# A change to a kernel

A Trainium2 kernel in Tile. Each change is traced through the code before it is run; then its result is given, and at the end why.

## The inputs

From the reference program:

~~~python
D_MODEL = 1024
BATCH = 1
SEQ = 256
DEPTH = 1
DEC_BATCH = 1
DEC_SEQ = 512
PAST_LEN = 128
PLE_DIM = 256
N_ATTN_HEADS = 8
ATTN_HEAD_DIM = 64
ATTN_WIDTH = N_ATTN_HEADS * ATTN_HEAD_DIM
DILATED_PATTERNS = ((128, 1), (512, 4), (2048, 16))
REL_BUCKETS = 32
REL_MAX_DISTANCE = 1024
SSD_HEADS = 8
SSD_HEAD_DIM = 64
SSD_INNER = SSD_HEADS * SSD_HEAD_DIM
SSD_GROUPS = 2
SSD_STATE = 128
SSD_CONV = 5
SSD_CHUNK = 128
CONV_DIM = SSD_INNER + 2 * SSD_GROUPS * SSD_STATE
MIX_WIDTH = ATTN_WIDTH + SSD_INNER
IN_PROJ = 3 * ATTN_WIDTH + SSD_INNER + CONV_DIM + 2 * SSD_HEADS
PROJ_SPLITS = (ATTN_WIDTH, 2 * ATTN_WIDTH, 3 * ATTN_WIDTH, 3 * ATTN_WIDTH + SSD_INNER, 3 * ATTN_WIDTH + SSD_INNER + CONV_DIM)
N_EXPERTS = 16
EXPERT_FF = 2816
CAPACITY_FACTOR = 2
EPS = 1e-6
kernel_name = 'hybrid_dilated_ssd_expert_choice_encoder'
_drawn_inputs = setup_inputs
def setup_inputs(seed: int = 0) -> dict:
    key = jax.random.key(seed)
    ks = jax.random.split(key, 24)
    f32 = jnp.float32
    nrm = lambda k, shape, scale: jax.random.normal(k, shape, f32) * scale
    gain = lambda k, shape: 1.0 + 0.05 * jax.random.normal(k, shape, f32)
    dt0 = jnp.exp(jax.random.uniform(ks[10], (DEPTH, 2, SSD_HEADS), f32, math.log(1e-3), math.log(1e-1)))
    return {
        'x_prompt': nrm(ks[0], (BATCH, SEQ, D_MODEL), 1.0),
        'x_sample': nrm(ks[1], (DEC_BATCH, DEC_SEQ, D_MODEL), 1.0),
        'p_prompt': nrm(ks[2], (DEPTH, BATCH, SEQ, PLE_DIM), 1.0),
        'p_sample': nrm(ks[3], (DEPTH, DEC_BATCH, DEC_SEQ, PLE_DIM), 1.0),
        'rel_bias': nrm(ks[4], (REL_BUCKETS, N_ATTN_HEADS), 0.2),
        'g_mix': gain(ks[5], (DEPTH, D_MODEL)),
        'w_in': nrm(ks[6], (DEPTH, D_MODEL, IN_PROJ), D_MODEL ** -0.5),
        'conv_w': nrm(ks[7], (DEPTH, SSD_CONV, CONV_DIM), SSD_CONV ** -0.5),
        'conv_b': nrm(ks[8], (DEPTH, CONV_DIM), 0.02),
        'dt_bias': dt0 + jnp.log(-jnp.expm1(-dt0)),
        'a_log': jnp.log(jax.random.uniform(ks[9], (DEPTH, 2, SSD_HEADS), f32, 1.0, 16.0)),
        'd_skip': gain(ks[11], (DEPTH, SSD_HEADS)),
        'g_ssd': gain(ks[12], (DEPTH, SSD_INNER)),
        'w_out': nrm(ks[13], (DEPTH, MIX_WIDTH, D_MODEL), MIX_WIDTH ** -0.5),
        'g_ffn': gain(ks[14], (DEPTH, D_MODEL)),
        'w_router': nrm(ks[15], (DEPTH, D_MODEL, N_EXPERTS), D_MODEL ** -0.5),
        'w_gate': nrm(ks[16], (DEPTH, N_EXPERTS, D_MODEL, EXPERT_FF), D_MODEL ** -0.5),
        'w_up': nrm(ks[17], (DEPTH, N_EXPERTS, D_MODEL, EXPERT_FF), D_MODEL ** -0.5),
        'w_down': nrm(ks[18], (DEPTH, N_EXPERTS, EXPERT_FF, D_MODEL), EXPERT_FF ** -0.5),
        'g_pg': gain(ks[19], (DEPTH, D_MODEL)),
        'w_pg': nrm(ks[20], (DEPTH, D_MODEL, D_MODEL), D_MODEL ** -0.5),
        'w_ple': nrm(ks[21], (DEPTH, PLE_DIM, D_MODEL), PLE_DIM ** -0.5),
        'g_ple': gain(ks[22], (DEPTH, D_MODEL)),
        'g_final': gain(ks[23], (D_MODEL,)),
    }
def setup_inputs(seed=0):
    import zlib
    import numpy as np
    out = dict(_drawn_inputs(seed))
    spreads = {}
    factors = {'rel_bias': 3.078, 'd_skip': 2.88, 'g_pg': 7.25, 'g_ple': 2.845, 'conv_b': 3.048}
    for name, (base, spread) in spreads.items():
        noise = np.random.default_rng([zlib.crc32(name.encode()), seed]).standard_normal(out[name].shape)
        drawn = base * np.exp(spread * noise) if base else spread * noise
        out[name] = __import__('jax').numpy.asarray(drawn.astype(out[name].dtype))
    for name, factor in factors.items():
        out[name] = (out[name] * factor).astype(out[name].dtype)
    return out
~~~

## The kernel

This version passes the check below. Parts that the changes do not touch are left out, as marked.

~~~python
import math
from contextlib import ExitStack
import numpy as np
import concourse.bass as bass
import concourse.tile as tile
# ... lines 6 to 11 stand in the diff
AF = mybir.ActivationFunctionType
ALU = mybir.AluOpType
AX = mybir.AxisListType
PSUM = bass.MemoryType.PSUM
DRAM = bass.MemoryType.DRAM
P = 128
D = 1024
KD = D // P
NT = 6
T = NT * P
GROUPS = ((2, 4), (0, 2))
H = 8
HD = 64
W = 512
FF = 2816
NE = 16
NC_E = FF // 256
CAPS = (64, 32)
NS = 96
PLE = 256
# ... lines 32 to 34 left out
class Group:
    def __init__(self, i):
        self.i = i
        self.t0, self.nt = GROUPS[i]
        self.n = self.nt * P
# ... lines 40 to 74 stand in the diff
        while self.n_split < self.n_use + n and self.split():
            pass
# ... lines 77 to 87 stand in the diff
                 g_final, c_masks, c_table, c_rows, y_prompt, y_sample):
    nc, E = tc.nc, mybir.EngineType
    S, Q = Group(0), Group(1)
    def rows(prompt, sample, t):
        return prompt[t * P:(t + 1) * P, :] if t < 2 else sample[(t - 2) * P:(t - 1) * P, :]
    x_rows = lambda t: rows(x_prompt[0], x_sample[0], t)
    p_rows = lambda t: rows(p_prompt[0, 0], p_sample[0, 0], t)
    y_rows = lambda t: rows(y_prompt[0], y_sample[0], t)
    def row_bcast(v, n):
        return bass.AP(tensor=v.tensor, offset=v.offset, ap=[[0, P], [1, n]])
    def pool(name, side):
# ... lines 99 to 125 stand in the diff
    def bank(tag, bufs):
        return psum.tile([P, 512], F32, tag=tag, bufs=bufs, name=tag)
    pA = lambda: bank("pA", 2)
    pB = lambda: bank("pB", 3)
    pT = lambda: bank("pT", 2)
    pO = lambda: bank("pO", 1)
    masks = cpool.tile([P, 6, P], F32, name="masks")
    ident, u_le, u_ge, m_gt, m_lt, ones = (masks[:, i, :] for i in range(6))
    mhalf = cpool.tile([P, 2], F32, name="mhalf")
    rowc = cpool.tile([64, 18], F32, name="rowc")
    feat = cpool.tile([P, 48], F32, name="feat")
    dtb = cpool.tile([P, 2 * H], F32, name="dtb")
    a_neg = cpool.tile([P, 2 * H], F32, name="a_neg")
    dsk = cpool.tile([P, H], F32, name="dsk")
    wr = cpool.tile([P, KD, NE], F32, name="wr")
    gate_s = cpool.tile([NS, NE], F32, name="gate_s")
    idx_i = cpool.tile([NS, NE], I32, name="idx_i")
    tbl = dram.tile([H, 1024], F32, name="tbl")
# ... lines 144 to 150 stand in the diff
        nc.tensor.matmul(out, lhsT=sh, rhs=ml, start=False, stop=False)
        nc.tensor.matmul(out, lhsT=sl, rhs=mh, start=False, stop=last)
    def rstd_of(p, ss, n, width):
        r = p.tile([P, n], F32, tag="rstd", bufs=3, name="rstd")
        nc.vector.tensor_scalar(r, ss, 1.0 / width, EPS, op0=ALU.mult, op1=ALU.add)
        nc.gpsimd.tensor_tensor(r, r, mhalf[:, :n], op=ALU.pow)
        return r
    def sumsq(p, src, scr):
# ... lines 159 to 166 stand in the diff
    def split_to(hi, lo, src):
        nc.scalar.activation(hi, src, AF.Copy)
        nc.vector.tensor_tensor(lo, src, hi, op=ALU.subtract)
    def heads(ap):
        return ap.rearrange("p (h e) -> p h e", e=HD)
    def bc(ap, n):
        return ap.unsqueeze(2).to_broadcast([ap.shape[0], ap.shape[1], n])
    pending, later = [], []
    def flush():
        due = pending + later
        pending.clear()
        later.clear()
        for f in due:
            g = f()
            if g:
                later.append(g)
    def drive(dense, side, per, keep=3):
        due = 0.0
        for unit, evac in dense:
            flush()
            due += per
            while due >= 1.0:
                due -= 1.0
                next(side, None)
            unit()
            pending.append(evac)
            ws.ahead(keep)
    def urgent(gen, offset=2000):
        while True:
            with tc.high_priority(offset=offset):
                if next(gen, gen) is gen:
                    return
            yield
    def chain(*gens):
        for gn in gens:
            yield from gn
    def beside(*gens):
        gens = list(gens)
        while gens:
            for gn in gens[:]:
                if next(gn, gens) is gens:
                    gens.remove(gn)
            yield
# ... lines 210 to 216 left out
        st, tok = {}, slice(0, g.n)
        for u, (m, n) in enumerate(m_list):
            res = {}
            def unit(u=u, m=m, n=n, res=res):
                if u == 0:
                    st["i"], st["w"] = ws.get()
                wh, wl = st["w"]
                res["o"] = o = pA()[:n, :g.n]
                for k in range(KD):
                    mm3(o, (wh[:, k, m:m + n], wl[:, k, m:m + n]), g.hk(k, tok), k == 0, k == KD - 1)
                if u == len(m_list) - 1:
                    ws.free(st["i"])
            yield unit, lambda res=res, m=m: evac(m, res["o"])
    def tok_units(g, evac):
        st = {}
        for t in range(g.nt):
            res = {}
            def unit(t=t, res=res):
                if t == 0:
                    st["i"], st["w"] = ws.get()
                wh, wl = st["w"]
                res["o"] = o = pA()[:, :256]
                for k in range(KD):
                    mm3(o, g.hk(k, slice(t * P, (t + 1) * P)), (wh[:, k, :], wl[:, k, :]), k == 0, k == KD - 1)
                if t == g.nt - 1:
                    ws.free(st["i"])
            yield unit, lambda res=res, t=t: evac(t, res["o"])
    two = [(0, P), (P, P)]
# ... lines 245 to 274 left out
    def units_z(g, func):
        for c in range(2):
            yield from tok_units(g, lambda t, o, c=c: (nc.scalar.activation(
                g.zs[:, t, c * 256:(c + 1) * 256], o, func), None)[1])
    def units_q(g):
        for c in range(2):
            yield from feat_units(g, two, lambda m, o, c=c: (nc.vector.tensor_scalar(
                g.qT[:, 2 * c + m // P, :], o, HD ** -0.5, None, op0=ALU.mult), None)[1])
    def units_k(g):
        for c in range(2):
            yield from feat_units(g, two, lambda m, o, c=c: (nc.scalar.activation(
                g.kT[:, 2 * c + m // P, :], o, AF.Copy), None)[1])
    def units_v(g):
        for c in range(2):
            yield from tok_units(g, lambda t, o, c=c: (nc.scalar.activation(
                g.v[:, t, c * 256:(c + 1) * 256], o, AF.Copy), None)[1])
    def steps_of_dt(g, q2):
        nt = g.nt
# ... lines 293 to 296 left out
        nc.scalar.activation(u, u, AF.Exp, scale=-1.0)
# ... lines 298 to 313 left out
    def ssd(g, q2):
        nt, n = g.nt, g.n
# ... lines 316 to 342 left out
        sums = q2.tile([P, 3, nt, 2 * H], F32, name="sums")
# ... lines 344 to 355 left out
        xm = q2.tile([P, n], F32, tag="ad", bufs=1, name="xmv")[:64]
# ... lines 357 to 370 left out
        rts = {}
# ... lines 372 to 374 left out
                r = q2.tile([64, 4, P], F32R, tag="rt", bufs=4 if nt > 2 else 2, name="rt")
# ... lines 376 to 417 left out
        for j in range(2 * nt + 4):
# ... lines 419 to 474 left out
            if k == 1 and 0 <= tp_ < nt:
# ... lines 476 to 478 left out
                for kk in range(2):
                    nc.scalar.activation(tmp[:, kk * 256:(kk + 1) * 256], y[:, kk * 256:(kk + 1) * 256], AF.Square,
                                         accum_out=ss[:, kk:kk + 1])
                r = rstd_of(q2, ss, 2, 256)
                for kk in range(2):
                    s_ = slice(kk * 256, (kk + 1) * 256)
# ... lines 485 to 487 left out
    def attn(g, q2, look):
        nt, n, depth = g.nt, g.n, 2 * look + 2
# ... lines 490 to 492 left out
        def stack(i, j):
# ... lines 494 to 501 left out
            nc.scalar.activation(k1[own], g.kT[own, i, :], AF.Copy)
            nc.scalar.activation(qs[own], g.qT[own, i, :], AF.Copy)
            nc.gpsimd.tensor_tensor(k2[own], g.kT[own, i, :], k1[own], op=ALU.subtract)
            nc.gpsimd.tensor_tensor(ql[own], g.qT[own, i, :], qs[own], op=ALU.subtract)
# ... lines 506 to 508 left out
            st8[i, j] = qs, k1, k2, s
        for i in range(look):
            for j in range(2):
# ... lines 512 to 518 stand in the diff
            if s < len(slots):
                i, t = slots[s]
                for j in range(2):
                    qs, k1, k2, _ = st8[i, j]
                    p = pB()
                    nc.tensor.matmul(p[:, :n], lhsT=qs[:, t * P:(t + 1) * P], rhs=k1, start=True, stop=False)
                    nc.tensor.matmul(p[:, :n], lhsT=qs[:, t * P:(t + 1) * P], rhs=k2, start=False, stop=True)
                    pl.append(p)
            pp = []
            if 0 <= s - 2 < len(slots):
                for j in range(2):
                    p = pT()
                    for k in range(nt):
                        nc.tensor.transpose(p[:, k * P:(k + 1) * P], lgs[s - 2][j][:, k * P:(k + 1) * P], ident)
                    pp.append(p[:, :n].rearrange("p (j q) -> p j q", j=nt))
            if 0 <= s - 3 < len(slots):
# ... lines 535 to 552 stand in the diff
                    nc.vector.tensor_scalar(st[:, 1:2], st[:, 0:1], -1.0, None, op0=ALU.mult)
                    nc.scalar.activation(lg, lg, AF.Exp, bias=st[:, 1:2], accum_out=st[:, 2:3])
                    lgs[s].append(lg)
                    sts.append(st)
            if pp:
# ... lines 558 to 616 stand in the diff
        for k in range(KD):
# ... lines 618 to 659 stand in the diff
        def load(t):
            pes[t] = pw.tile([P, PLE], F32, tag="pe", bufs=2, name="pe")
# ... lines 662 to 678 stand in the diff
                if c == 0 and t + 1 < NT:
                    turn(t + 1)
# ... lines 681 to 694 stand in the diff
    hqs = pool("hqs", "right")
    qtmp = pool("qtmp", "left")
    tp = pool("setup", "left")
    ht = [hts.tile([P, KD, S.n], F32R, name=f"h{i}") for i in range(2)]
    hq = [hqs.tile([P, KD, Q.n], F32R, name=f"hq{i}") for i in range(2)]
# ... lines 700 to 706 stand in the diff
    Q.zs = qtmp.tile([P, Q.nt, W], F32, name="zsq")
    Q.dtr = qtmp.tile([P, Q.nt, 2 * H], F32, name="dtrq")
    Q.xp = [qtmp.tile([P, Q.n + 4], F32, name=f"xpq{b}") for b in range(2)]
    Q.dtraw = qtmp.tile([16, Q.n], F32, name="dtrawq")
    gm = nrm.tile([P, D], F32, name="gm")
    def load_x(t):
        xt = nrm.tile([P, D], F32, tag="xt", bufs=2, name="xt")
        nc.sync.dma_start(xt, x_rows(t))
        return xt
    def norm_x(xt):
        norm(xt, gm, nrm.tile([P, D], F32, tag="scr", bufs=1, name="scr"))
    mview = c_masks.rearrange("p (m s) -> p m s", m=6)
    xq = [load_x(Q.t0)]
# ... lines 720 to 727 stand in the diff
    nc.scalar.activation(warm, mhalf, AF.Square)
    def setup():
        fr = tp.tile([48, P], F32, name="fr")
        gf = tp.tile([KD, P], F32, name="gf")
# ... lines 732 to 736 left out
        nc.sync.dma_start(dtb, row_bcast(dt_bias[0].rearrange("a h -> (a h)"), 2 * H))
# ... lines 738 to 756 left out
        for c0, n in ((0, 512), (512, 511)):
# ... lines 758 to 766 left out
    def norm_s():
        for t in range(S.nt):
            xt = load_x(S.t0 + t)
# ... lines 770 to 775 left out
    prep = setup()
    next(prep)
    for t in range(2):
        norm_x(xq[t])
        turn_in(Q, t, xq[t], 0)
        turn_in(Q, t, xq[t], 4)
    ws.ahead(1)
    next(prep)
    drive(units_xbc(Q, False), beside(prep, steps_of_dt(Q, qtmp)), 1)
    tp.release()
    x_s = norm_s()
    drive(units_z(Q, AF.Silu), beside(skews(), x_s), 2)
# ... lines 788 to 794 stand in the diff
    flush()
    p2.release()
    qtmp.release()
    hqs.release()
    nrm.release()
# ... lines 800 to 805 stand in the diff
    S.dtr = sbc.tile([P, S.nt, 2 * H], F32, name="dtr")
    S.xp = [xps.tile([P, S.n + 4], F32, name=f"xp{b}") for b in range(2)]
    S.dtraw = xps.tile([16, S.n], F32, name="dtraw")
    p2 = pool("attq", "right")
# ... lines 810 to 816 stand in the diff
    flush()
    for j in range(4):
        for t_ in (S.xsT, S.bcT):
            nc.scalar.activation(t_[:, j], t_[:, j], AF.Silu)
    p2.release()
    xps.release()
    qkvq.release()
    sst = pool("ssdt", "left")
# ... lines 825 to 831 stand in the diff
        flush()
    flush()
    sst.release()
# ... lines 835 to 1017 stand in the diff
    l, s = i[:, None], i[None, :]
    m = np.stack([l == s, l <= s, l >= s, l > s, l < s, np.ones((P, P), bool)], axis=1)
    return np.ascontiguousarray(m.reshape(P, 6 * P).astype(np.float32))
def _rows():
# ... lines 1022 to 1024 left out
    return np.ascontiguousarray(np.concatenate([var[:, None], 1.0 - var[:, None], sel], axis=1))
# ... lines 1026 to 1041 left out
def kernel(**inputs):
# ... lines 1043 to 1048 left out
    for name, a in given:
        arrays[f"in_{name}"] = a
        args.append(nc.dram_tensor(f"in_{name}", a.shape, mybir.dt.from_np(a.dtype), kind="ExternalInput").ap())
    for i, (shape, dtype) in enumerate(_OUTS):
        args.append(nc.dram_tensor(f"out_{i}", shape, mybir.dt.from_np(np.dtype(dtype)), kind="ExternalOutput").ap())
# ... lines 1054 to 1057 left out
~~~

## The check

Each version is built for the chip and then run in the instruction-level simulator with its race detector on. The run must end, and the outputs must be finite and agree with the reference within bounds. A version can fail by a data race, a semaphore race, a deadlock, NaN or inf, wrong values, a read of memory that it has not written, or a refusal by the build. The simulator fills memory that was never written with NaN and refuses most reads of bytes that still belong to an earlier tile. Tile gives a tile its slot at its first write; tiles of one tag take their slots in the order in which the code first writes them, while other ready work may be reordered; a deadlock over slots is found when the kernel is built.

## Change 1, to the kernel above

~~~diff
--- before.py
+++ after.py
@@ -6,6 +6,7 @@
 from concourse import mybir
 from concourse._compat import with_exitstack
 F32 = mybir.dt.float32
+BF16 = mybir.dt.bfloat16
 F32R = mybir.dt.float32r
 I32 = mybir.dt.int32
 U32 = mybir.dt.uint32
@@ -40,35 +41,47 @@
 class Stream:
     def __init__(self, nc, items):
         self.nc, self.items = nc, items
-        self.raw_free, self.hl_free, self.raw, self.hl = [], [], {}, {}
+        self.free_raw, self.free_pairs, self.raw, self.hl = [], [], {}, {}
         self.n_dma = self.n_split = self.n_use = 0
-    def add_raw(self, pool, tags):
-        self.raw_free += [(pool, t) for t in tags]
+        self.retired, self.joining = None, (None, [])
+    def add(self, pool, n_raw, n_pairs=0):
+        self.free_raw += [(pool, f"r{i}") for i in range(n_raw)]
+        self.free_pairs += [((pool, f"h{i}"), (pool, f"l{i}")) for i in range(n_pairs)]
         self.pump()
-    def add_hl(self, pool, tags):
-        self.hl_free += [(pool, t) for t in tags]
+    def join(self, pool):
+        self.joining = pool, []
+    def retire(self, pool):
+        self.free_raw = [s for s in self.free_raw if s[0] is not pool]
+        self.retired = pool
+    def tile(self, slot, i, dtype):
+        k, n = self.items[i][1:]
+        t = slot[0].tile([P, 2048], dtype, tag=slot[1], bufs=1, name="ws")
+        return t[:, :k * n].rearrange("p (k n) -> p k n", k=k)
     def pump(self):
-        while self.raw_free and self.n_dma < len(self.items):
-            pool, tag = self.raw_free.pop(0)
-            src, k, n = self.items[self.n_dma]
-            r = pool.tile([P, 2048], F32, tag=tag, bufs=1, name="raw")
-            r = r[:, :k * n].rearrange("p (k n) -> p k n", k=k)
-            self.nc.sync.dma_start(r, src)
-            self.raw[self.n_dma] = r, (pool, tag)
+        while self.free_raw and self.n_dma < len(self.items):
+            s = self.free_raw.pop(0)
+            t = self.tile(s, self.n_dma, F32)
+            self.nc.sync.dma_start(t, self.items[self.n_dma][0])
+            self.raw[self.n_dma] = t, s
             self.n_dma += 1
     def split(self):
-        if self.n_split >= self.n_dma or not self.hl_free:
+        i = self.n_split
+        if i >= self.n_dma or not self.free_pairs:
             return False
-        r, slot = self.raw.pop(self.n_split)
-        k, n = r.shape[1], r.shape[2]
-        pool, tag = self.hl_free.pop(0)
-        hi, lo = (pool.tile([P, 2048], F32R, tag=tag + x, bufs=1, name="w" + x)[:, :k * n].rearrange(
-            "p (k n) -> p k n", k=k) for x in "hl")
-        self.nc.scalar.activation(hi, r, AF.Copy)
-        self.nc.vector.tensor_tensor(lo, r, hi, op=ALU.subtract)
-        self.hl[self.n_split] = (hi, lo), (pool, tag)
+        pair = self.free_pairs.pop(0)
+        hi, lo = (self.tile(s, i, F32R) for s in pair)
+        raw, s = self.raw.pop(i)
+        self.nc.scalar.activation(hi, raw, AF.Copy)
+        self.nc.vector.tensor_tensor(lo, raw, hi, op=ALU.subtract)
+        self.hl[i] = (hi, lo), pair
         self.n_split += 1
-        self.raw_free.append(slot)
+        if s[0] is self.joining[0]:
+            self.joining[1].append(s)
+            if len(self.joining[1]) == 2:
+                self.free_pairs.append(tuple(self.joining[1]))
+                self.joining = None, []
+        elif s[0] is not self.retired:
+            self.free_raw.append(s)
         self.pump()
         return True
     def ahead(self, n):
@@ -77,11 +90,11 @@
     def get(self):
         while self.n_split <= self.n_use:
             if not self.split():
-                raise ValueError("no buffer for the next weights")
+                raise ValueError("no slot for the next weights")
         self.n_use += 1
         return self.n_use - 1, self.hl[self.n_use - 1][0]
     def free(self, i):
-        self.hl_free.append(self.hl.pop(i)[1])
+        self.free_pairs.append(self.hl.pop(i)[1])
 @with_exitstack
 def block_kernel(ctx, tc, x_prompt, x_sample, p_prompt, p_sample, rel_bias, g_mix, w_in, conv_w, conv_b, dt_bias,
                  a_log, d_skip, g_ssd, w_out, g_ffn, w_router, w_gate, w_up, w_down, g_pg, w_pg, w_ple, g_ple,
@@ -99,27 +112,33 @@
         return tc.alloc_tile_pool(name=name, bufs=1, side=side, reuse_waits="tile")
     def cols(w, c0, n):
         return w[:, c0:c0 + n].rearrange("(k p) c -> p k c", p=P), w.shape[0] // P, n
+    def halves(w, c0, n):
+        k = 2048 // n
+        return [cols(w[r:r + k * P, :], c0, n) for r in range(0, w.shape[0], k * P)]
     proj_xbc = [cols(w_in[0], 2048 + 256 * c, 256) for c in range(4)]
     proj_xbc.insert(1, cols(w_in[0], 3072, 16))
     proj_z = [cols(w_in[0], 1536 + 256 * c, 256) for c in range(2)]
     proj_q, proj_k, proj_v = ([cols(w_in[0], 512 * j + 256 * c, 256) for c in range(2)] for j in range(3))
-    proj_o = [cols(w_out[0], 256 * c, 256) for c in range(4)]
-    items = 2 * (proj_xbc + proj_z + proj_v + proj_q + proj_k) + 2 * proj_o
-    items.append((w_ple[0].rearrange("(k p) c -> p k c", p=P), 2, D))
-    steps = [(e, c) for e in range(NE) for c in range(NC_E)]
-    DLAG = 2
-    for i in range(len(steps) + DLAG):
+    proj_o = [cols(w_out[0][r:r + 512, :], 512 * c, 512) for r in (512, 0) for c in range(2)]
+    items = 2 * (proj_xbc + proj_z + proj_v + proj_q + proj_k) + proj_o
+    cuts = [(f, min(512, FF - f)) for f in range(0, FF, 512)]
+    steps = [(e, f, n) for e in range(NE) for f, n in cuts]
+    PLE_AT = 44
+    for i in range(len(steps) + 1):
+        if i == PLE_AT:
+            items.append((w_ple[0].rearrange("(k p) c -> p k c", p=P), 2, D))
         if i < len(steps):
-            e, c = steps[i]
-            items += [cols(w_gate[0, e], 256 * c, 256), cols(w_up[0, e], 256 * c, 256)]
-        if i >= DLAG:
-            e, c = steps[i - DLAG]
-            items.append((w_down[0, e, 256 * c:256 * (c + 1), :].rearrange("(j p) d -> p j d", p=P), 2, D))
-    items += [cols(w_pg[0], 256 * c, 256) for c in range(4)]
+            e, f, n = steps[i]
+            items += halves(w_gate[0, e], f, n) + halves(w_up[0, e], f, n)
+        if i >= 1:
+            e, f, n = steps[i - 1]
+            items += [(w_down[0, e, r:r + 256, :].rearrange("(j p) d -> p j d", p=P), 2, D)
+                      for r in range(f, f + n, 256)]
+    items += halves(w_pg[0], 0, 512) + halves(w_pg[0], 512, 512)
     ws = Stream(nc, items)
     cpool = pool("consts", "left")
-    raw_a = pool("raw_a", "left")
-    hl_1 = pool("hl_1", "left")
+    w_a = pool("w_a", "left")
+    mxa = pool("mxa", "left")
     mxs = pool("mxs", "left")
     dram = ctx.enter_context(tc.tile_pool(name="dram", bufs=1, space=DRAM))
     psum = ctx.enter_context(tc.tile_pool(name="psum", bufs=1, space=PSUM))
@@ -144,7 +163,6 @@
     tbl_rep = dram.tile([H, P, 1024], F32, name="tbl_rep")
     hn_d = dram.tile([T, D], F32, name="hn_d")
     acc_d = dram.tile([T, D], F32, name="acc_d")
-    e_d = dram.tile([T, D], F32, name="e_d")
     def mm3(out, st, mv, first, last):
         (sh, sl), (mh, ml) = st, mv
         nc.tensor.matmul(out, lhsT=sh, rhs=mh, start=first, stop=False)
@@ -159,8 +177,8 @@
         ss = p.tile([P, 1], F32, tag="ss", bufs=3, name="ss")
         nc.scalar.activation(scr, src, AF.Square, accum_out=ss)
         return ss
-    def transposes(src, k0, k, n=P):
-        p = pT()
+    def transposes(src, k0, k, n=P, bank=None):
+        p = (bank or pT)()
         for j in range(k):
             nc.tensor.transpose(p[:, j * n:(j + 1) * n], src[:, (k0 + j) * P:(k0 + j + 1) * P], ident[:n, :n])
         return p[:, :k * n].rearrange("p (j q) -> p j q", j=k)
@@ -512,7 +530,7 @@
                 stack(i, j)
                 yield
         slots = [(i, t) for i in range(4) for t in range(nt)]
-        lgs, pts = {}, {}
+        lgs, pts, st_of = {}, {}, {}
         po = None
         for s in range(len(slots) + 3):
             pl = []
@@ -535,18 +553,17 @@
                 ia, ta = slots[s - 3]
                 if ta == 0:
                     po = pO()
-                for k in range(nt):
-                    for j in range(2):
-                        h = 2 * ia + j
-                        nc.tensor.matmul(po[j * HD:(j + 1) * HD, ta * P:(ta + 1) * P],
-                                         lhsT=g.v[:, k, h * HD:(h + 1) * HD], rhs=pts[s - 3][j][:, k, :],
-                                         start=k == 0, stop=k == nt - 1, skip_group_check=True)
+                for j in range(2):
+                    h, c = 2 * ia + j, ta * P + j * HD
+                    for k in range(nt):
+                        nc.tensor.matmul(po[:, c:c + HD], lhsT=pts[s - 3][j][:, k, :],
+                                         rhs=g.v[:, k, h * HD:(h + 1) * HD], start=k == 0, stop=k == nt - 1)
             sts = []
             if pl:
                 lgs[s] = []
                 for j in range(2):
                     lg = g.lg[s % 3][:, j, :]
-                    st = q2.tile([P, 4], F32, tag="st", bufs=4, name="st")
+                    st = q2.tile([P, 4], F32, tag="st", bufs=10, name="st")
                     u0 = 384 - P * t - u_0
                     nc.vector.tensor_tensor_reduce(lg, pl[j][:, :n], st8[i, j][3][:, u0:u0 + n], 1.0, NEG,
                                                    op0=ALU.add, op1=ALU.max, accum_out=st[:, 0:1])
@@ -558,59 +575,60 @@
                 pts[s - 2] = [g.pt[:, 2 * (s % 2) + j].rearrange("p (k q) -> p k q", k=nt) for j in range(2)]
                 nc.scalar.activation(pts[s - 2][0], pp[0], AF.Copy)
                 nc.vector.tensor_copy(pts[s - 2][1], pp[1])
-            for j, st in enumerate(sts):
-                nc.vector.reciprocal(st[:, 3:4], st[:, 2:3])
-                nc.vector.tensor_scalar(lgs[s][j], lgs[s][j], st[:, 3:4], None, op0=ALU.mult)
-            if 0 <= s - 3 < len(slots) and ta == nt - 1:
-                nc.scalar.activation(g.qT[:, ia, :], po[:, :n], AF.Copy)
+            st_of[s] = sts
+            if 0 <= s - 3 < len(slots):
+                for j, st in enumerate(st_of[s - 3]):
+                    h, c = 2 * ia + j, ta * P + j * HD
+                    nc.vector.reciprocal(st[:, 3:4], st[:, 2:3])
+                    nc.vector.tensor_scalar(g.om[ta][:, h * HD:(h + 1) * HD], po[:, c:c + HD], st[:, 3:4], None,
+                                            op0=ALU.mult)
             if s < len(slots) and i + look < 4 and t < 2:
                 stack(i + look, t)
             yield
-    def units_out(g, order, last):
+    def units_out(part, order, mp):
         wo, tiles = {}, {}
-        def prep(t):
-            tok = slice(t * P, (t + 1) * P)
-            mh = wk.tile([P, KD, P], F32R, tag="mh", bufs=2, name="mh")
-            ml = wk.tile([P, KD, P], F32R, tag="ml", bufs=2, name="ml")
-            for k0, src in ((4, g.xsT[:, :, tok]), (0, g.qT[:, :, tok])):
-                split_to(mh[:, k0:k0 + 4, :], ml[:, k0:k0 + 4, :], src)
-            xm = wk.tile([P, D], F32, tag="xm", bufs=2, name="xm")
-            nc.sync.dma_start(xm, x_rows(g.t0 + t))
-            tiles[t] = mh, ml, xm
-        prep(0)
-        for t, c in order:
-            if t not in tiles:
-                prep(t)
-            mh, ml, xm = tiles[t]
+        def prep(g, t):
+            if (g.i, t) not in tiles:
+                src = g.xsT[:, :, t * P:(t + 1) * P] if part else transposes(g.om[t], 0, 4)
+                tiles[g.i, t] = [mp.tile([P, 4, P], F32R, tag="m" + x, bufs=2, name="m" + x) for x in "hl"]
+                split_to(*tiles[g.i, t], src)
+        prep(*order[0][:2])
+        for u, (g, t, c) in enumerate(order):
             res = {}
-            def unit(t=t, c=c, mh=mh, ml=ml, res=res):
+            def unit(g=g, t=t, c=c, u=u, res=res):
+                prep(g, t)
                 if c not in wo:
                     wo[c] = ws.get()
+                mh, ml = tiles[g.i, t]
                 wh, wl = wo[c][1]
                 res["p"] = p = pA()
-                for k in range(KD):
-                    mm3(p[:, :256], (mh[:, k, :], ml[:, k, :]), (wh[:, k, :], wl[:, k, :]), k == 0, k == KD - 1)
-                if t == last:
+                for k in range(4):
+                    mm3(p, (mh[:, k, :], ml[:, k, :]), (wh[:, k, :], wl[:, k, :]), k == 0, k == 3)
+                if all(x[2] != c for x in order[u + 1:]):
                     ws.free(wo[c][0])
-            def evac(c=c, xm=xm, res=res):
-                s_ = slice(c * 256, (c + 1) * 256)
-                with tc.high_priority(offset=200):
-                    nc.vector.tensor_tensor(xm[:, s_], xm[:, s_], res["p"][:, :256], op=ALU.add)
+                for x in order[u + 1:u + 3]:
+                    if (x[0].i, x[1]) not in tiles:
+                        prep(*x[:2])
+                        break
+            def evac(g=g, t=t, c=c, u=u, res=res):
+                s_ = slice(c * 512, (c + 1) * 512)
+                xm = g.xm[t]
+                nc.vector.tensor_tensor(xm[:, s_], xm[:, s_], res["p"], op=ALU.add)
+                if part == 0 and all(x[:2] != (g, t) for x in order[u + 1:]):
+                    to_route.append(router(g, t, xm))
             yield unit, evac
-            if c == 2 and t + 1 < g.nt and t + 1 not in tiles:
-                prep(t + 1)
-            if c == 3:
-                g.rt.append(router(g, wk, t, xm))
-    def router(g, wk, t, xm):
+    to_route, route_act = [], []
+    def router(g, t, xm):
         row = slice((g.t0 + t) * P, (g.t0 + t + 1) * P)
-        hn = wk.tile([P, D], F32, tag="hn", bufs=1, name="hn")
+        hn = fin.tile([P, D], F32, tag="hn", bufs=2, name="hn")
         r = rstd_of(wk, sumsq(wk, xm, hn), 1, D)
-        xT = wk.tile([P, KD, P], F32, tag="xT", bufs=1, name="xT")
+        xT = fin.tile([P, KD, P], F32, tag="xT", bufs=2, name="xT")
         nc.sync.dma_start(acc_d[row, :], xm)
         for k0 in (0, 4):
             src = transposes(xm, k0, 4)
             nc.scalar.activation(xT[:, k0:k0 + 4, :], src, AF.Copy)
-        nc.vector.scalar_tensor_tensor(hn, xm, r, g.gff, op0=ALU.mult, op1=ALU.mult)
+        nc.gpsimd.tensor_tensor(hn, xm, gff, op=ALU.mult)
+        nc.scalar.activation(hn, hn, AF.Copy, scale=r)
         nc.sync.dma_start(hn_d[row, :], hn)
         yield
         pr = pB()
@@ -618,42 +636,36 @@
             nc.tensor.matmul(pr[:, :NE], lhsT=xT[:, k, :], rhs=wr[:, k, :], start=k == 0, stop=k == KD - 1)
         st = wk.tile([P, 4], F32, tag="st3", bufs=2, name="st3")
         af = wk.tile([P, NE], F32, tag="af", bufs=2, name="af")
-        nc.vector.tensor_scalar(af, pr[:, :NE], r, None, op0=ALU.mult)
-        nc.vector.tensor_reduce(st[:, 0:1], af, axis=AX.X, op=ALU.max)
-        nc.vector.tensor_scalar(st[:, 1:2], st[:, 0:1], -1.0, None, op0=ALU.mult)
-        g.last_act = nc.scalar.activation(af, af, AF.Exp, bias=st[:, 1:2], accum_out=st[:, 2:3])
+        nc.vector.tensor_reduce(st[:, 0:1], pr[:, :NE], axis=AX.X, op=ALU.max)
+        nc.vector.tensor_scalar(st[:, 1:2], st[:, 0:1], r, -1.0, op0=ALU.mult, op1=ALU.mult)
+        route_act.append(nc.scalar.activation(af, pr[:, :NE], AF.Exp, bias=st[:, 1:2], scale=r, accum_out=st[:, 2:3]))
         nc.vector.reciprocal(st[:, 3:4], st[:, 2:3])
         nc.vector.tensor_scalar(af, af, st[:, 3:4], None, op0=ALU.mult)
         yield
-        p = pO() if g is S else pT()
+        p = pO()
         nc.tensor.transpose(p[:NE, :P], af, ident)
-        g.last_dve = nc.vector.tensor_copy(g.aff[:, t * P:(t + 1) * P], p[:NE, :P])
-        yield
-    def routers(g):
+        nc.vector.tensor_copy(affs[0][g.row:g.row + NE, t * P:(t + 1) * P], p[:NE, :P])
+        g.routed += 1
+        yield
+    def routers():
         while True:
-            if g.rt:
-                cur = g.rt.pop(0)
-                yield from cur
+            if to_route:
+                yield from to_route.pop(0)
             else:
                 yield
-    def top_k(g):
-        cap = CAPS[g.i]
-        s0 = sum(CAPS[:g.i])
-        for r8 in range(s0, s0 + cap, 8):
-            s_ = slice(r8, r8 + 8)
-            nc.vector.max(vals[:, s_], g.aff)
-            nc.vector.max_index(idx_u[:, s_], vals[:, s_], g.aff)
-            if r8 + 8 < s0 + cap:
-                nc.vector.match_replace(g.aff, vals[:, s_], g.aff, -1.0)
-            yield
-        s_ = slice(s0, s0 + cap)
-        g.last_dve = nc.vector.tensor_copy(idx_f[:, s_], idx_u[:, s_])
-        if g.t0:
-            nc.vector.tensor_scalar(idx_f[:, s_], idx_f[:, s_], float(g.t0 * P), None, op0=ALU.add)
-        yield
+    def after(g, gen):
+        while g.routed < g.nt:
+            yield
+        yield from gen
+    def top_k(r):
+        n = NE if r < FIRST_Q else 32 + NE
+        s_, a, b = slice(8 * r, 8 * r + 8), affs[r % 2][:n], affs[(r + 1) % 2][:n]
+        nc.vector.max(vals[:n, s_], a)
+        if r < ROUNDS - 1:
+            nc.vector.match_replace(b, vals[:n, s_], a, -1.0)
+        nc.vector.max_index(idx_u[:n, s_], vals[:n, s_], a)
     def ple():
-        pw = pool("ple", "right")
-        gpl = pw.tile([P, D], F32, name="gpl")
+        gpl = xms.tile([P, D], F32, tag="x5", bufs=1, name="gpl")
         nc.sync.dma_start(gpl, row_bcast(g_ple[0], D))
         wi, wp = ws.get()
         pes, pts = {}, {}
@@ -662,17 +674,17 @@
             nc.sync.dma_start(pes[t], p_rows(t))
         def turn(t):
             peh, pel = (pw.tile([P, 2, P], F32R, tag="pe" + x, bufs=2, name="pe" + x) for x in "hl")
-            split_to(peh, pel, transposes(pes[t], 0, 2))
+            split_to(peh, pel, transposes(pes[t], 0, 2, bank=pO))
             pts[t] = peh, pel
         load(0)
         load(1)
         turn(0)
         yield
         for t in range(NT):
-            ev = pw.tile([P, D], F32, tag="ev", bufs=4, name="ev")
+            evs[t] = ev = pw.tile([P, D], F32, tag=f"ev{t}", bufs=1, name="ev")
             for c in range(2):
                 s_ = slice(c * 512, (c + 1) * 512)
-                p = pB()
+                p = pO()
                 for k in range(2):
                     mm3(p, (pts[t][0][:, k, :], pts[t][1][:, k, :]), (wp[0][:, k, s_], wp[1][:, k, s_]), k == 0, k == 1)
                 nc.scalar.activation(ev[:, s_], p, AF.Copy)
@@ -681,14 +693,14 @@
                     if t + 2 < NT:
                         load(t + 2)
                 yield
-            scr = wk.tile([P, D], F32, tag="hn", bufs=1, name="scr")
+            scr = pw.tile([P, D], BF16, tag="scr", bufs=1, name="scr")
             r = rstd_of(wk, sumsq(wk, ev, scr), 1, D)
-            nc.vector.scalar_tensor_tensor(ev, ev, r, gpl, op0=ALU.mult, op1=ALU.mult)
-            nc.sync.dma_start(e_d[t * P:(t + 1) * P, :], ev)
+            nc.gpsimd.tensor_tensor(ev, ev, gpl, op=ALU.mult)
+            nc.scalar.activation(ev, ev, AF.Copy, scale=r)
         ws.free(wi)
-        pw.release()
-    S.qT, S.xsT = (mxs.tile([P, 4, S.n], F32, name=x) for x in ("qT", "xsT"))
-    Q.qT, Q.xsT = (mxs.tile([P, 4, Q.n], F32, name=x) for x in ("qTq", "xsTq"))
+    for g, x in ((S, ""), (Q, "q")):
+        g.xsT = mxs.tile([P, 4, g.n], F32, name="xsT" + x)
+    Q.om = [mxa.tile([P, W], F32, name=f"omq{t}") for t in range(Q.nt)]
     hts = pool("hts", "right")
     qkvq = pool("qkvq", "right")
     nrm = pool("norms", "right")
@@ -700,7 +712,8 @@
     for g, h in ((S, ht), (Q, hq)):
         g.hk = lambda k, tok, h=h: (h[0][:, k, tok], h[1][:, k, tok])
         g.hT = lambda k0, tok, h=h: (h[0][:, k0:k0 + 4, tok], h[1][:, k0:k0 + 4, tok])
-        g.dt_known, g.rt = False, []
+        g.dt_known, g.routed = False, 0
+    Q.qT = qkvq.tile([P, 4, Q.n], F32, name="qTq")
     Q.kT = qkvq.tile([P, 4, Q.n], F32, name="kTq")
     Q.v = qkvq.tile([P, Q.nt, W], F32, name="vq")
     Q.bcT = qtmp.tile([P, 4, Q.n], F32, name="bcTq")
@@ -720,8 +733,7 @@
     nc.sync.dma_start(ident, mview[:, 0, :])
     nc.gpsimd.dma_start(gm, row_bcast(g_mix[0], D))
     xq.append(load_x(Q.t0 + 1))
-    ws.add_raw(raw_a, ["raw0", "raw1"])
-    ws.add_hl(hl_1, ["a", "b"])
+    ws.add(w_a, 2, 2)
     nc.sync.dma_start(masks[:, 1:, :], mview[:, 1:, :])
     nc.vector.memset(mhalf, -0.5)
     warm = tp.tile([P, 2], F32, name="warm")
@@ -788,7 +800,7 @@
     p2 = pool("ssdq", "left")
     Q.xs = p2.tile([P, Q.nt, W], F32, name="xsq")
     side = beside(ssd(Q, p2), x_s)
-    drive(chain(units_v(Q), units_q(Q), units_k(Q)), side, 1.25)
+    drive(chain(units_v(Q), units_q(Q), units_k(Q)), side, 1.4)
     for _ in side:
         flush()
     flush()
@@ -800,6 +812,7 @@
     skv = pool("skv", "left")
     sbc = pool("sbc", "left")
     xps = pool("xps", "right")
+    S.qT = skv.tile([P, 4, S.n], F32, name="qT")
     S.kT = skv.tile([P, 4, S.n], F32, name="kT")
     S.v = skv.tile([P, S.nt, W], F32, name="v")
     S.bcT = sbc.tile([P, 4, S.n], F32, name="bcT")
@@ -810,7 +823,7 @@
     Q.lg = [p2.tile([P, 2, Q.n], F32, name=f"lgq{i}") for i in range(3)]
     Q.pt = p2.tile([P, 4, Q.n], F32, name="ptq")
     side = beside(attn(Q, p2, 2), steps_of_dt(S, sbc))
-    drive(units_xbc(S, True), side, 1.5)
+    drive(units_xbc(S, True), side, 1.25)
     for _ in side:
         flush()
     flush()
@@ -825,7 +838,7 @@
     S.zs = sst.tile([P, S.nt, W], F32, name="zs")
     S.xs = sst.tile([P, S.nt, W], F32, name="xs")
     side = ssd(S, sst)
-    drive(units_z(S, AF.Silu), side, 1.125)
+    drive(units_z(S, AF.Silu), side, 0.8)
     drive(units_v(S), side, 1.125)
     drive(chain(units_q(S), units_k(S)), side, 1)
     for _ in side:
@@ -835,183 +848,201 @@
     sbc.release()
     hts.release()
     wk = pool("work", "right")
-    Q.aff, S.aff = (wk.tile([NE, g.n], F32, name="aff") for g in (Q, S))
-    vals = wk.tile([NE, NS], F32, name="vals")
-    idx_u = wk.tile([NE, NS], U32, name="idxu")
-    idx_f = wk.tile([NE, NS], F32, name="idxf")
-    S.gff = Q.gff = wk.tile([P, D], F32, tag="g0", bufs=1, name="gff")
-    nc.sync.dma_start(S.gff, row_bcast(g_ffn[0], D))
+    ROUNDS = CAPS[S.i] // 8
+    FIRST_Q = ROUNDS - CAPS[Q.i] // 8
+    S.row, Q.row = 0, 32
+    affs = [wk.tile([32 + NE, S.n], F32, name=f"aff{i}") for i in range(2)]
+    vals = wk.tile([32 + NE, CAPS[S.i]], F32, name="vals")
+    idx_u = wk.tile([32 + NE, CAPS[S.i]], U32, name="idxu")
+    idx_f = wk.tile([32 + NE, CAPS[S.i]], F32, name="idxf")
+    for a in affs:
+        nc.gpsimd.memset(a, -1.0)
+    xms = pool("xms", "right")
+    for g in (S, Q):
+        g.xm = [xms.tile([P, D], F32, tag=f"x{g.t0 + t}", bufs=1, name="xm") for t in range(g.nt)]
+        for t in range(g.nt):
+            nc.sync.dma_start(g.xm[t], x_rows(g.t0 + t))
+    oms = pool("oms", "right")
+    S.om = [oms.tile([P, W], F32, tag=f"o{t}", bufs=1, name="om") for t in range(S.nt)]
     at = pool("atts", "right")
     S.lg = [at.tile([P, 2, S.n], F32, name=f"lg{i}") for i in range(3)]
     S.pt = at.tile([P, 4, S.n], F32, name="pt")
-    def choices_q():
-        rq = routers(Q)
-        while len(Q.rt) < 2:
-            yield
-        for _ in range(6):
-            next(rq)
-            yield
-        yield from top_k(Q)
-    mix, chq = attn(S, at, 1), choices_q()
-    drive(units_out(Q, [(t, c) for c in range(4) for t in range(2)], 1), beside(mix, chq), 2.4)
+    mix = attn(S, at, 1)
+    every = [(g, t) for g in (S, Q) for t in range(g.nt)]
+    drive(units_out(4, [(g, t, c) for g, t in every for c in range(2)], at), mix, 1.5)
     for _ in mix:
         flush()
-        next(chq, None)
+    flush()
     flush()
     at.release()
     skv.release()
-    hl_2 = pool("hl_2", "right")
-    ws.add_hl(hl_2, ["c", "d"])
-    raw_b = pool("raw_b", "right")
-    ws.add_raw(raw_b, [f"rb{i}" for i in range(4)])
-    rts = routers(S)
-    drive(units_out(S, [(t, c) for t in range(4) for c in range(4)], 3), beside(rts, chq), 1, 4)
-    for _ in chq:
-        pass
     mxs.release()
-    ew = pool("expert", "left")
-    raw_c = pool("raw_c", "left")
-    ws.add_raw(raw_c, [f"rc{i}" for i in range(2)])
-    xw, py, hvs, hts_, wds = {}, {}, {}, {}, {}
+    fin = pool("fin", "left")
+    gff = fin.tile([P, D], F32, name="gff")
+    nc.sync.dma_start(gff, row_bcast(g_ffn[0], D))
+    w_b = pool("w_b", "right")
+    ws.add(w_b, 3, 1)
+    w_d = pool("w_d", "right")
+    ws.add(w_d, 4)
+    rts = routers()
+    order = [(g, t, c) for pr in (((S, 0), (S, 1)), ((S, 2),), ((S, 3),), ((Q, 0),), ((Q, 1),)) for c in range(2) for g, t in pr]
+    units = units_out(0, order, fin)
+    drive((next(units) for _ in range(8)), rts, 1.5, 2)
+    flush()
+    while S.routed < S.nt:
+        next(rts)
+    for r in range(FIRST_Q):
+        top_k(r)
+    drive(units, rts, 2, 0)
+    flush()
+    xw, py, hvs, hts_, evs = {}, {}, {}, {}, {}
     def gather(e):
-        xg = wk.tile([NS, D], F32, tag="xm", bufs=2, name="xg")
+        xg = xms.tile([NS, D], F32, tag=f"x{e % 2}", bufs=1, name="xg")
         nc.gpsimd.indirect_dma_start(out=xg, out_offset=None, in_=hn_d,
                                      in_offset=bass.IndirectOffsetOnAxis(ap=idx_i[:, e:e + 1], axis=0))
         xw[e] = xg
     def turn_x(e):
         xg = xw[e]
-        xh, xl = (wk.tile([P, KD, P], F32R, tag=t, bufs=2, name="xe") for t in ("mh", "ml"))
+        xh, xl = (xep.tile([P, KD, P], F32R, tag="x" + t, bufs=2, name="xe") for t in "hl")
         for k0 in (0, 4):
             src = transposes(xg, k0, 4, NS)
             split_to(xh[:, k0:k0 + 4, :NS], xl[:, k0:k0 + 4, :NS], src)
         xw[e] = xh, xl
-    emb = ple()
-    next(emb)
-    flush()
-    for _ in urgent(chain((next(rts) for _ in range(4)), top_k(S))):
-        next(emb, None)
-    for _ in emb:
-        pass
-    with tc.issue_after(S.last_act.ins):
-        ws.ahead(1)
-    with tc.high_priority(offset=2000):
-        p = pO()
-        nc.tensor.transpose(p[:NS, :NE], idx_f, ident[:NE, :NE])
-        nc.tensor.transpose(p[:NS, NE:2 * NE], vals, ident[:NE, :NE])
-        i_dve = nc.vector.tensor_copy(idx_i, p[:NS, :NE])
-        i_act = nc.scalar.activation(gate_s, p[:NS, NE:2 * NE], AF.Copy)
-        gather(0)
-        turn_x(0)
-    with tc.issue_after(i_dve.ins), tc.issue_after(i_act.ins):
-        ws.ahead(3)
-    def gate_up(i):
-        e, c = steps[i]
+    while Q.routed < Q.nt:
+        next(rts)
+    fin.release()
+    mxa.release()
+    xep = pool("xep", "left")
+    w_c = pool("w_c", "left")
+    ws.add(w_c, 3)
+    for r in range(FIRST_Q, ROUNDS):
+        top_k(r)
+    sq, tq = slice(32, 32 + NE), slice(8 * FIRST_Q, 8 * ROUNDS)
+    nc.vector.tensor_scalar(idx_f[:NE], idx_u[:NE], float(S.t0 * P), None, op0=ALU.add)
+    nc.vector.tensor_copy(idx_f[sq, tq], idx_u[sq, tq])
+    p = pO()
+    for u, (x, y) in enumerate(((idx_f, idx_i), (vals, gate_s))):
+        cs, cq = slice(32 * u, 32 * u + NE), slice(32 * u + 16, 32 * u + 16 + NE)
+        nc.tensor.transpose(p[:64, cs], x[:NE], ident[:NE, :NE])
+        nc.tensor.transpose(p[:32, cq], x[sq, tq], ident[sq, sq])
+        i_dve = nc.vector.tensor_copy(y[:64], p[:64, cs])
+        i_dve = nc.vector.tensor_copy(y[64:], p[:32, cq])
+    gather(0)
+    turn_x(0)
+    with tc.issue_after(i_dve.ins):
+        ws.ahead(2)
+    def up_proj(i):
+        e, f, n = steps[i]
         xh, xl = xw[e]
-        p = pA()
-        for j in range(2):
+        p = pA()[:NS, :n]
+        kc = 2048 // n
+        for k0 in range(0, KD, kc):
             wi, (wh, wl) = ws.get()
-            for k in range(KD):
-                mm3(p[:NS, j * 256:(j + 1) * 256], (xh[:, k, :NS], xl[:, k, :NS]), (wh[:, k, :], wl[:, k, :]),
-                    k == 0, k == KD - 1)
+            for k in range(kc):
+                mm3(p, (xh[:, k0 + k, :NS], xl[:, k0 + k, :NS]), (wh[:, k, :], wl[:, k, :]),
+                    k0 + k == 0, k0 + k == KD - 1)
             ws.free(wi)
             ws.ahead(3)
-        sg = ew.tile([NS, 256], F32, tag="sg", bufs=1, name="sg")
-        hv = ew.tile([NS, 256], F32, tag="hv", bufs=2, name="hv")
-        return p, sg, hv
+        return p
+    def turn_h(i):
+        n = steps[i][2]
+        j = n // P
+        hth, htl = (oms.tile([P, 4, NS], F32R, tag=x, bufs=1, name="ht")[:, :j] for x in ("o3", "o4"))
+        split_to(hth, htl, transposes(hvs.pop(i), 0, j, NS))
+        hts_[i] = hth, htl
     def down(i):
-        e, c = steps[i]
-        if c == 0:
+        e, f, n = steps[i]
+        if f == 0:
             py[e] = [pB(), pB()]
-        wi, (wh, wl) = ws.get()
         hh, hl = hts_.pop(i)
-        for j in range(2):
-            kt = 2 * c + j
-            for n in range(2):
-                cs = slice(512 * n, 512 * n + 512)
-                mm3(py[e][n][:NS, :], (hh[:, j, :], hl[:, j, :]), (wh[:, j, cs], wl[:, j, cs]),
-                    kt == 0, kt == 2 * NC_E - 1)
-        ws.free(wi)
-        ws.ahead(3)
+        for r in range(n // 256):
+            wi, (wh, wl) = ws.get()
+            for j in range(2):
+                for c in range(2):
+                    cs = slice(512 * c, 512 * c + 512)
+                    mm3(py[e][c][:NS, :], (hh[:, 2 * r + j, :], hl[:, 2 * r + j, :]), (wh[:, j, cs], wl[:, j, cs]),
+                        f + r + j == 0, f + n == FF and 2 * r + j == n // P - 1)
+            ws.free(wi)
+            ws.ahead(3)
     def emit(e):
-        ye = wk.tile([NS, D], F32, tag="hn", bufs=1, name="ye")
+        ye = xms.tile([NS, D], F32, tag="x2", bufs=1, name="ye")
         for n in range(2):
             nc.scalar.activation(ye[:, n * 512:(n + 1) * 512], py[e][n][:NS, :], AF.Copy, scale=gate_s[:, e:e + 1])
         nc.gpsimd.indirect_dma_start(out=acc_d, out_offset=bass.IndirectOffsetOnAxis(ap=idx_i[:, e:e + 1], axis=0),
                                      in_=ye, in_offset=None, compute_op=ALU.add)
-    raw_d = pool("raw_d", "left")
-    ws.add_raw(raw_d, [f"rd{i}" for i in range(3)])
-    gpg, gfi = (wk.tile([P, D], F32, tag=x, bufs=1, name=x) for x in ("g0", "xT"))
+    gpg, gfi = (xms.tile([P, D], F32, tag=f"x{i}", bufs=1, name="g") for i in (3, 4))
     nc.sync.dma_start(gpg, row_bcast(g_pg[0], D))
     nc.sync.dma_start(gfi, row_bcast(g_final, D))
     ws.ahead(3)
-    n_steps = len(steps)
-    for i in range(n_steps + DLAG):
-        if i < n_steps:
-            e, c = steps[i]
-            if c == 3 and e + 1 < NE:
+    emb = None
+    for i in range(len(steps) + 1):
+        if i == 8:
+            ws.join(w_b)
+        if i == PLE_AT - 4:
+            ws.retire(w_d)
+        if i == PLE_AT:
+            w_d.release()
+            pw = pool("ple", "right")
+            emb = ple()
+        if emb:
+            next(emb, None)
+        if i < len(steps):
+            e, f, n = steps[i]
+            if e + 1 < NE and f == 512:
                 gather(e + 1)
-            if c == 8 and e + 1 < NE:
+            if e + 1 < NE and f == 1536:
                 turn_x(e + 1)
-            p, sg, hv = gate_up(i)
-        if 0 <= i - 1 < n_steps:
-            hv1 = hvs.pop(i - 1)
-            src = transposes(hv1, 0, 2, NS)
-        if i < n_steps:
-            nc.scalar.activation(sg, p[:NS, :256], AF.Silu)
-            nc.vector.tensor_tensor(hv, sg, p[:NS, 256:], op=ALU.mult)
-            hvs[i] = hv
-        if 0 <= i - 1 < n_steps:
-            hth = ew.tile([P, 2, NS], F32R, tag="hth", bufs=2, name="hth")
-            htl = ew.tile([P, 2, NS], F32R, tag="htl", bufs=2, name="htl")
-            split_to(hth, htl, src)
-            hts_[i - 1] = hth, htl
-        if i >= DLAG:
-            down(i - DLAG)
-            if steps[i - DLAG][1] == NC_E - 1:
-                emit(steps[i - DLAG][0])
+            pg = up_proj(i)
+            sg = oms.tile([NS, 512], F32, tag="o0", bufs=1, name="sg")[:, :n]
+            hvs[i] = oms.tile([NS, 512], F32, tag=f"o{1 + i % 2}", bufs=1, name="hv")[:, :n]
+            nc.scalar.activation(sg, pg, AF.Silu)
+        if i >= 1:
+            turn_h(i - 1)
+        if i < len(steps):
+            pu = up_proj(i)
+            nc.vector.tensor_tensor(hvs[i], sg, pu, op=ALU.mult)
+        if i >= 1:
+            down(i - 1)
+            if steps[i - 1][1] + steps[i - 1][2] == FF:
+                emit(steps[i - 1][0])
     wg = [ws.get() for _ in range(4)]
-    raw_d.release()
-    raw_c.release()
-    ew.release()
-    raw_b.release()
+    w_c.release()
     q5 = pool("ph5", "right")
     xs5 = {}
     def tail_prep(t):
         tok = slice(t * P, (t + 1) * P)
-        xt = q5.tile([P, D], F32, tag="xt5", bufs=4, name="xt5")
-        et = q5.tile([P, D], F32, tag="et5", bufs=3, name="et5")
+        xt = xms.tile([P, D], F32, tag=f"x{(0, 1, 2, 5)[t % 4]}", bufs=1, name="xt5")
         nc.sync.dma_start(xt, acc_d[tok, :])
-        nc.sync.dma_start(et, e_d[tok, :])
         xg = q5.tile([P, D], F32, tag="xg5", bufs=2, name="xg5")
         nc.vector.tensor_tensor(xg, xt, gpg, op=ALU.mult)
-        xh, xl = (wk.tile([P, KD, P], F32R, tag=g_, bufs=2, name="x5") for g_ in ("mh", "ml"))
+        xh, xl = (xep.tile([P, KD, P], F32R, tag="x" + t_, bufs=2, name="x5") for t_ in "hl")
         for k0 in (0, 4):
             split_to(xh[:, k0:k0 + 4, :], xl[:, k0:k0 + 4, :], transposes(xg, k0, 4))
-        r = rstd_of(wk, sumsq(wk, xt, q5.tile([P, D], F32, tag="scr5", bufs=2, name="scr5")), 1, D)
-        xs5[t] = xt, et, xh, xl, r
+        r = rstd_of(wk, sumsq(wk, xt, q5.tile([P, D], BF16, tag="scr5", bufs=2, name="scr5")), 1, D)
+        xs5[t] = xt, evs[t], xh, xl, r
     tail_prep(0)
     for t in range(NT):
         if t + 1 < NT:
             tail_prep(t + 1)
         xt, et, xh, xl, r = xs5.pop(t)
         sg = q5.tile([P, D], F32, tag="sg5", bufs=2, name="sg5")
-        for c in range(4):
-            s_ = slice(c * 256, (c + 1) * 256)
+        for c in range(2):
+            s_ = slice(c * 512, (c + 1) * 512)
             p = pA()
-            wh, wl = wg[c][1]
             for k in range(KD):
-                mm3(p[:, :256], (xh[:, k, :], xl[:, k, :]), (wh[:, k, :], wl[:, k, :]), k == 0, k == KD - 1)
-            nc.scalar.activation(sg[:, s_], p[:, :256], AF.Sigmoid, scale=r)
+                wh, wl = wg[2 * c + k // 4][1]
+                mm3(p, (xh[:, k, :], xl[:, k, :]), (wh[:, k % 4, :], wl[:, k % 4, :]), k == 0, k == KD - 1)
+            nc.scalar.activation(sg[:, s_], p, AF.Sigmoid, scale=r)
             nc.vector.tensor_tensor(sg[:, s_], sg[:, s_], et[:, s_], op=ALU.mult)
             nc.vector.tensor_tensor(sg[:, s_], sg[:, s_], xt[:, s_], op=ALU.add)
-        r = rstd_of(wk, sumsq(wk, sg, q5.tile([P, D], F32, tag="scr5", bufs=2, name="scr5")), 1, D)
+        r = rstd_of(wk, sumsq(wk, sg, q5.tile([P, D], BF16, tag="scr5", bufs=2, name="scr5")), 1, D)
         for h in range(2):
             s_ = slice(h * 512, (h + 1) * 512)
             nc.vector.scalar_tensor_tensor(sg[:, s_], sg[:, s_], r, gfi[:, s_], op0=ALU.mult, op1=ALU.mult)
             nc.sync.dma_start(y_rows(t)[:, s_], sg[:, s_])
-    for p in (q5, hl_2, wk):
+    for p in (q5, pw, w_b, oms, xms, wk):
         p.release()
-    for p in (hl_1, raw_a, cpool):
+    for p in (xep, w_a, cpool):
         p.release()
 def _masks():
     i = np.arange(P)
~~~

### Trace

**Step 1. Hunks in order.**
- `BF16` is added.
- `Stream` is rewritten: raw slots `r*`, pairs `(h*, l*)`, `join` and `retire`, one `tile` helper.
- The item list is reordered: `proj_o` as 512x512 blocks, expert steps of 512 columns, `PLE_AT = 44`.
- Pools `w_a`, `mxa` appear; `e_d` goes; `transposes` takes a bank.
- `attn`: `po` becomes token-major, normalisation moves to the `po` evacuation into `g.om`, `st` gets 10 buffers.
- `units_out`, `router`, `top_k`, `ple` are rewritten (`affs` pair, rows 0 and 32).
- `qT` moves to `qkvq`/`skv`; drive rates change.
- The tail has new pools `xms`, `oms`, `fin`, `w_b`, `w_d`, `xep`, `w_c`, and a new expert loop.

**Step 2. Item order against `get` order.** `cuts` has 5 pieces of 512 and one of 256, so `steps` has 96 entries. Item index i gives gate halves, up halves, then the down pieces of i-1. The loop runs `pg = up_proj(i)`, `pu = up_proj(i)`, `down(i - 1)`: the same order. A 512 step has 2+2+2 items; a 256 step has k = 8, `kc = 8`, so 1+1+1. At i = 44 the `w_ple` item comes first, and `next(emb, None)` runs `ws.get()` before `up_proj(44)`. `w_pg` items are (c0,k0-3),(c0,k4-7),(c1,...), read as `wg[2 * c + k // 4]`. `proj_o` starts with rows 512, matching `units_out(4, ...)` first. All agree.

**Step 3. Can `get` run out of pairs?** Part 4 holds `wo[0]` and `wo[1]`, with exactly two pairs from `ws.add(w_a, 2, 2)`; both are freed at u = 10 and 11. Part 0 holds two of three. `join(w_b)` at i = 8 takes two of its three raw slots as the fourth pair. `ple` holds one over about 13 steps, while `up_proj` and `down` free each item before the next `get`. The four final `wg` gets need four pairs: `ple` has freed its own by then. There is no starvation.

**Step 4. Is `w_d` empty when released at 44?** `retire` at 40 filters `free_raw`, and a split slot of `w_d` is not returned. Raw slots number at most 2+1+4+3 = 10. Steps 40 to 43 split about 21 items, so every `w_d` item, being among the next 10, has been consumed. `pw` then stands on the right stack above `w_b`.

**Step 5. Stack order and space.** Left: `w_a`, `mxa`, `mxs`, `skv`; then `fin` after `mxs.release()`, then `fin`, `mxa` released, then `xep`, `w_c`. Right: `wk`, `xms`, `oms`, `at`; then `w_b`, `w_d`/`pw`, `q5`. Each release is at the top.
Expert phase in bytes: `w_a` 49152, `xep` 16384, `w_c` 24576, `xms` 24576, `oms` 8192+1536, `w_b` 40960, `w_d` 32768 give 198144. Printed constants add about 4.2K and `wk` about 5.3K: about 207.6K bytes, under about 212,800 (the Trainium skill's SBUF page calls about 208 KiB usable). `pw` is 24576+2048+4096+2048 = 32768, exactly `w_d`. `q5` at 20480 is below the released `w_c`. The S attention phase has left-out tiles, so no total is formed.

**Step 6. Attention.** Step s=3: `po[:, c:c + HD]`, c = `ta*128 + j*64`, with lhsT [keys, queries] and rhs [keys, 64]; the shape is right. Each group closes over k before the next `start` in that bank, so clearing bits (not data, PSUM page) harms no open sum. `st` is live from s to s+3, eight tiles, against 10 buffers. `pts` slot `s % 2` is written at s and read at s+1. Normalising after the product is linear, so values hold. `lgs` is not scaled any more, consistently.

**Step 7. `units_out` slots (`mh`, `ml`, two buffers).** Part 0: u=0 prepares S1; u=2 prepares S2 after the last matmul on S0; u=4 prepares S3 after S1; u=6 prepares Q0 after S2; u=8 prepares Q1 after S3. The slot reused always has its readers emitted first. The first eight units of `order` cover all four S tokens, so `while S.routed < S.nt` ends.

**Step 8. Router and `top_k`.** `exp(r*pr - r*max)` is the old softmax since r > 0. `affs` is fully written by `memset(a, -1.0)`. ROUNDS = 8, FIRST_Q = 4. Round 3 writes `affs[0][:16]`; round 4 reads `affs[0][:48]`, where Q rows 32 to 47 came from the router. Rows 16 to 31 and Q columns 256 up are -1. `vals[:16]` has all 64 columns, rows 32 to 47 have 32 to 63: exactly what `x[:NE]` and `x[sq, tq]` read. Offsets: S gets 256, Q gets 0. Slots 0-63 are S, 64-95 are Q.

**Step 9. Two row tiles into one bank?** `x[:NE]` starts at partition 0 and `x[sq, tq]` at 32, both transposed into `p` of one `pO` bank, at quadrant 0, back to back. The PSUM page says different row tiles must not access one bank at once. Same-engine order is only queue order, so no printed wait separates them. Column ranges `cs` and `cq` are disjoint, so no bytes are shared. The measured collision is between row tiles of one tiling mode; these have outputs of 64 and 32 partitions, thus unlike tiles. The Trainium skill does not say what happens across unlike modes. This stays open. The u=1 transposes follow the DVE copies from the same tile.

**Step 10. Reused tags.** `x0`/`x1` go from `Q.xm` to `xg`, `x2` to `ye`, `x3`/`x4` to `gpg`/`gfi`, `x5` to `gpl`, then `xt5`; each earlier reader is emitted before. `o3` and `o4` are rewritten in `turn_h(i-1)` after `down(i-2)`. `hv` alternates `o1`/`o2`. `evs[t]` is complete long before the tail: about 14 `next` calls out of 53.

**Step 11. Operands and accumulation.** GpSimd products have SBUF operands only. The BF16 `scr` is a discarded output; the sum goes to fp32 `ss`. `down` starts at f+r+j = 0 and stops at the last 128 rows of FF for both banks. `py` takes two `pB` banks per expert, with `emit(e)` before the next pair.

**Step 12. Weighing.** Nothing certain to fail was found. The one possible fault is the row-tile pair of Step 9, a bank conflict if the check models overlapping unlike tiles. Next in risk is the release of `w_d` at 44, closed by `elif s[0] is not self.retired` with enough splits. The forecast is a pass, with B as the main alternative.

Verdict before the run: it passes the check (chance of passing: 69 in 100).

### Result

The version failed with a data race.

~~~text
PsumBankConflict: PSUM bank conflict (core 0): PE WRITE(pO_4804) and the earlier PE WRITE(pO_4804) both use PSUM bank 7, partitions 0-31, and nothing orders them: the earlier instruction is PE instruction #2529 and engine PE is only synchronized with PE instructions through #2528. PSUM collision: two Tensor Engine matmuls from different row tiles (stationary operands at SBUF partitions 0 and 32, tiling mode 32x128) write the same PSUM bank quadrant (partitions 0-63 and 0-31) without ordering. The PE array runs different row tiles of one tiling mode concurrently; on trn2 this is NRT error 1004 (PSUM_COLLISION) at 4 or more fp32 columns per matmul and silently wrong sums at 1-2 columns.
Prior Instruction I-4805 :  PE Matmult wait:S[DVE_49]>=588 out=[dt.float32@pO_4804_set:[[512, 64], [1, 16]]] in=[dt.float32@masks_72_set:[[768, 16], [1, 16]], dt.float32@idxf_3305_set:[[64, 16], [1, 64]]] start_tensor_calc=True stop_tensor_calc=True is_transpose=True tile_size=(32, 64) tile_position=(0, 0)  update:S[PE_49]++1
Current Instruction I-4806 :  PE Matmult wait:S[DVE_49]>=589 out=[dt.float32@pO_4804_set+16:[[512, 32], [1, 16]]] in=[dt.float32@masks_72_set+24608:[[768, 16], [1, 16]], dt.float32@idxf_3305_set+2080:[[64, 16], [1, 32]]] start_tensor_calc=True stop_tensor_calc=True is_transpose=True tile_size=(32, 32) tile_position=(32, 0)  update:S[PE_49]++1
~~~

## Trying a fix

Step 9 left this pair open. I-4805 is `x[:NE]` at SBUF partition 0, I-4806 is `x[sq, tq]` at 32. Both write bank 7, partitions 0-31, in mode 32x128. Here each row tile gets its own bank; distinct columns do not suffice.

~~~diff
--- before.py
+++ after.py
@@ -922,10 +922,11 @@
     nc.vector.tensor_copy(idx_f[sq, tq], idx_u[sq, tq])
     p = pO()
+    pq = pT()
     for u, (x, y) in enumerate(((idx_f, idx_i), (vals, gate_s))):
         cs, cq = slice(32 * u, 32 * u + NE), slice(32 * u + 16, 32 * u + 16 + NE)
         nc.tensor.transpose(p[:64, cs], x[:NE], ident[:NE, :NE])
-        nc.tensor.transpose(p[:32, cq], x[sq, tq], ident[sq, sq])
+        nc.tensor.transpose(pq[:32, cq], x[sq, tq], ident[sq, sq])
         i_dve = nc.vector.tensor_copy(y[:64], p[:64, cs])
-        i_dve = nc.vector.tensor_copy(y[64:], p[:32, cq])
+        i_dve = nc.vector.tensor_copy(y[64:], pq[:32, cq])
     gather(0)
     turn_x(0)
~~~

`p` now receives only row tile 0 and `pq` only row tile 32, in two live tiles and so in two banks. Both `u` rounds keep that split. `pT` has two buffers; earlier tiles are evacuated before reuse, and `turn_x(0)` can reuse `pq` after its last copy, so no slot cycle appears. No SBUF is added. The main risk is a fault in the expert loop or the tail that the first race hid. Chance of passing: 85 in 100.

The patched version passed the check.

The run confirms that separate banks remove the conflict, and nothing later in the kernel failed; the patched version was not run on a chip. The patch cures the fault and adds no ordering between the two transposes. It keeps the stacked rows of the change and gives up a `pT` buffer until the copies from `pq` are done. A bank for each row tile is not the only cure: a wait between the two transposes would order them, and copying Q's rows to partition 0 first would put both in one row tile.

## Why change 1 failed

The deciding rule is the PSUM page's: different row tiles may not access one bank at the same time, and software has to order them. Tile gives two TensorE accesses queue order only, which is not enough here. Before the change `idx_f` and `vals` were transposed whole from partition 0, so both transposes into that tile came from one row tile.

A chip would be harmed if the two overlap: the PSUM page reports error 1004 at four or more fp32 columns, and here there are 16. That this pair overlaps on a chip was not run.

The trace in hindsight. Step 9 had the pair, the bank and the rule, then left the case open because "these have outputs of 64 and 32 partitions, thus unlike tiles". It took output width to decide the tiling mode. The message calls the mode 32x128 although the tile sizes are (32, 64) and (32, 32); both have 16 contraction rows in a 32-row tile.

The TensorE page takes the row tile from the partition where the operands start, and the PSUM page puts its prohibition in terms of row tiles. `x[:NE]`, `x[sq, tq]` and the single `p` were printed. Step 12 then forecast a pass with the missing order already in hand.

Step 9's "Same-engine order is only queue order, so no printed wait separates them" was right for these two TensorE transposes.

To carry over. When a change moves a matmul's or transpose's operands to another start partition in SBUF, check whether a neighbouring PE write from another row tile shares its PSUM bank and quadrant with no wait between the two; disjoint columns and queue order do not make it safe.
